# A change to a kernel

A Trainium2 kernel in raw Bass. Each change is traced through the code before it is run; then its result is given, and at the end why.

## The inputs

From the reference program:

~~~python
D_MODEL = 1024
BATCH = 1
SEQ = 256
DEPTH = 2
EPS = 1e-6
NEG_INF = -1e30
HEAD_DIM = 64
ATT_HEADS = 8
ATT_WIDTH = ATT_HEADS * HEAD_DIM
MOBA_BLOCK = 256
MOBA_TOPK = 3
MOBA_Q_CHUNK = 32
ROPE_THETA = 10000.0
CONV_WIDTH = 256
CONV_GROUPS = 4
CONV_KERNEL = 31
GLA_HEADS = 4
GLA_DK = 64
GLA_DV = 64
GLA_KWIDTH = GLA_HEADS * GLA_DK
GLA_VWIDTH = GLA_HEADS * GLA_DV
GLA_GATE_RANK = 16
GLA_TAU = 16.0
GLA_CHUNK = 64
MIX_WIDTH = ATT_WIDTH + CONV_WIDTH + GLA_VWIDTH
IN_WIDTH = 3 * ATT_WIDTH + 2 * CONV_WIDTH + 2 * GLA_KWIDTH + 2 * GLA_VWIDTH + GLA_GATE_RANK
D_FF = 2816
FFN_RES = 0.5
N_MOD = 9
DEPTH_2 = 4
N_MIXERS = 3
MEM_LEN = 256
DA_HEADS = 8
DA_QK_DIM = 64
DA_V_DIM = 2 * DA_QK_DIM
Q_BLOCK = 128
REL_BUCKETS = 32
REL_MAX_DIST = 128
HG_EXPAND = 128
HG_HEADS = D_MODEL // HG_EXPAND
HG_V_DIM = D_MODEL // HG_HEADS
HG_CHUNK = 64
SG_CHUNK = 128
SG_GROUPS = 8
SG_WIDTH = D_MODEL
SG_GROUP_DIM = SG_WIDTH // SG_GROUPS
CA_HEADS = 4
CA_HEAD_DIM = D_MODEL // CA_HEADS
def setup_inputs(seed=0):
    out = dict(first_inputs(seed))
    for name, value in second_inputs(seed + 1).items():
        if name != "x":
            out[name + "_2"] = value
    return out
def setup_inputs(seed=0):
    import zlib
    import numpy as np
    out = dict(_drawn_inputs(seed))
    spreads = {}
    factors = {'ffn1_norm': 2.807,
     'q_norm': 8.0,
     'k_norm': 8.0,
     'conv_b': 2.83,
     'conv_norm_g': 2.887,
     'conv_norm_b': 5.801,
     'gla_gate_b': 5.476,
     'gla_out_norm': 5.093,
     'ffn2_norm': 3.195,
     'norm_cross_2': 8.0,
     'norm_mem_2': 8.0,
     'norm_final_2': 2.819,
     'da_lk1_2': 3.573,
     'da_lk2_2': 6.297,
     'da_subln_2': 3.188,
     'hg_lower_bounds_2': 5.121,
     'hg_onorm_2': 6.033,
     'sg_vnorm_2': 8.0}
    for name, (base, spread) in spreads.items():
        noise = np.random.default_rng([zlib.crc32(name.encode()), seed]).standard_normal(out[name].shape)
        drawn = base * np.exp(spread * noise) if base else spread * noise
        out[name] = __import__('jax').numpy.asarray(drawn.astype(out[name].dtype))
    for name, factor in factors.items():
        out[name] = (out[name] * factor).astype(out[name].dtype)
    return out
~~~

## The kernel

This version passes the check below. Parts that the changes do not touch are left out, as marked.

~~~python
from contextlib import ExitStack
import numpy as np
import concourse.bass as bass
from concourse import mybir
F32 = mybir.dt.float32
F32R = mybir.dt.float32r
I32 = mybir.dt.int32
ALU = mybir.AluOpType
ACT = mybir.ActivationFunctionType
AX = mybir.AxisListType
P = 128
D = 1024
KT = D // P
S = 256
ST = S // P
DEPTH1 = 2
DEPTH2 = 4
DFF = 2816
STEPS = DFF // 256
# ... lines 20 to 22 left out
SLOTS = 4
UNIT = 2048
AHEAD = SLOTS - 1
# ... lines 26 to 34 left out
for _name, _n in (("ident", 128), ("ones", 128), ("block", 128), ("rope", 128), ("causal", 384),
# ... lines 36 to 40 left out
def shape_constants():
    c = np.zeros((P, N_CONST), np.float32)
    def put(name, a):
        at, n = CONST[name]
# ... lines 45 to 49 left out
    rope = np.zeros((P, P))
    for m in range(P):
        if m % HD < HD // 2:
            rope[m + HD // 2, m] = -1.0
        else:
            rope[m - HD // 2, m] = 1.0
    put("rope", rope)
# ... lines 57 to 83 left out
    at = 0
# ... lines 85 to 91 left out
_rows(1, (("norm_mix_2", 32), ("norm_cross_2", 32), ("norm_ffn_2", 32), ("da_subln_2", 2),
          ("hg_onorm_2", 1), ("q_norm", 2), ("k_norm", 2), ("gla_out_norm", 2)))
_rows(2, (("ada_b0", 72),))
_rows(3, (("ada_b1", 72),))
class Stage:
# ... lines 97 to 103 stand in the diff
        self.reads, self.modnorm, self.units, self.src = reads, modnorm, units, src
# ... lines 105 to 111 stand in the diff
        self.what, self.cols, self.token_major = what, cols, token_major
class Plan:
    def __init__(self):
        self.stream = []
        self.slot = 0
        self.uses = [0] * SLOTS
        self.reads = [0] * SLOTS
        self.stages = []
    def unit(self, src, size, what, cols=256, token_major=False, bank=True):
        s = self.slot
        u = Unit(len(self.stream), s, self.uses[s], self.reads[s], what, cols, token_major, bank)
# ... lines 123 to 125 left out
        self.slot = (s + 1) % SLOTS
        return u
    def columns(self, w, c0, n, what, token_major=False, cols=256, bank=True):
        view = w.rearrange("(k p) m -> p k m", p=P)
        return [self.unit(view[:, :, c0 + 256 * i:c0 + 256 * i + cols], KT * cols, (what, i), cols, token_major, bank)
                for i in range(n)]
    def ffn(self, w_in, w_out):
        self.slot = 0
        a_view = w_in.rearrange("(k p) m -> p k m", p=P)
        st = Stage(kind="ffn", uses=list(self.uses), reads=list(self.reads), pos=len(self.stream))
# ... lines 136 to 143 left out
        self.slot = 2
        self.slot = 0
        for j in range(1, STEPS):
            ab(j)
            out(j - 1)
        self.slot = 2
        out(STEPS - 1)
        self.slot = 0
        return st
def build(nc, a, out):
    ctx = ExitStack()
    with ctx:
# ... lines 156 to 160 left out
        whi = sb("whi", [P, SLOTS, UNIT], F32R)
        wlo = sb("wlo", [P, SLOTS, UNIT], F32R)
        x = sb("x", [P, KT, S])
        hhi = sb("hhi", [P, KT, S], F32R)
        hlo = sb("hlo", [P, KT, S], F32R)
        mhi = sb("mhi", [P, KT, S], F32R)
        mlo = sb("mlo", [P, KT, S], F32R)
# ... lines 168 to 171 left out
        mods = sb("mods", [P, 2 * N_MOD * KT])
        gain = sb("gain", [P, KT])
        scale_out = sb("scale_out", [P, KT])
        silu_c = sb("silu_c", [P, KT])
        taps = sb("taps", [P, DEPTH1, 2, CONV_K])
        rstd = sb("rstd", [P, 2, S])
        cs = sb("cs", [P, 2, S])
        gate_w = sb("gate_w", [P, DEPTH1, S])
        lower = sb("lower", [P, 2, KT])
# ... lines 181 to 183 left out
        ps = ctx.enter_context(nc.psum_tensor("ps", [P, 8, 512], F32))
# ... lines 185 to 190 left out
        def col(name, i=0, n=1):
            tile, at = ROWS[name]
            return vec[:, tile, at + i:at + i + n]
# ... lines 194 to 201 left out
        norm_x = work(0, KT, S)
        silu_a, product = work(2048, 2, S), work(2560, 2, S)
        tok = work(2048, ST, D)
        ada_acc, ada_raw = work(3584, 4, 256), work(4608, ADA_BUFS, KT, 256)
# ... lines 206 to 235 left out
        xk, xv, xq = work(2048, KT, S), work(4096, ST, D), work(6144, KT, S)
# ... lines 237 to 240 left out
        used = [sem(f"unit_used{i}") for i in range(SLOTS)]
        read = [sem(f"bank_read{i}") for i in range(SLOTS)]
        q = {n: sem(n) for n in (
# ... lines 244 to 246 left out
            "ffn_out norm_sq norm_ss norm_ln norm_rs norm_gain norm_t norm_hi norm_lo "
# ... lines 248 to 259 left out
        PRO = Lane("pro_v", "vec cols line pos ang sin_a sin_b sin_c sin_d sin_e sin_f sin cos_a cos_b cos_c "
# ... lines 261 to 264 left out
        plan = Plan()
        stages = plan.stages
        tally = dict.fromkeys("norm modnorm ffn gn heads masked pairs tree rope project out diff".split(), 0)
# ... lines 268 to 271 left out
        def norm(name, i, ready, bank, mod=None, source=None):
            st = Stage(kind="norm", i=take("norm"), gain=(name, KT * i), ready=ready, bank=bank, mod=mod,
                       source=source, free=last_use[0], pos=len(plan.stream), reads=list(plan.reads),
                       modnorm=take("modnorm", mod is not None))
            stages.append(st)
            return st
        def project(name, units, src="h", l=0):
            if src == "h":
                last_use[0] = units[-1]
            stages.append(Stage(kind="project", units=units, src=src, name=name, l=l, free=()))
            return units
        def out_project(w, mod=None):
            units = plan.columns(w, 0, 4, "out")
            last_use[0] = units[-1]
            stages.append(Stage(kind="out", mixer=stages[-1], units=units, mod=mod, i=take("out")))
            return [(read[u.slot], u.read + 1) for u in units]
        def ffn(w_in, w_out, mod=None, ada=None):
            st = plan.ffn(w_in, w_out)
            st.i, st.mod, st.ada = take("ffn"), mod, ada
            last_use[0] = Unit(0, 1, plan.uses[1] - 1, 0, None)
            stages.append(st)
            return [(q["x_new"], 4 * st.i + p + 1) for p in range(4)]
        stages.append(Stage(kind="prologue"))
        norm("norm_mem_2", 0, [(q["tok_copied"], p + 1) for p in range(4)], 4, source="mem")
        stages.append(Stage(kind="start"))
        ready = [(q["tok_copied"], p + 5) for p in range(4)]
        for l in range(DEPTH1):
            norm("ffn1_norm", l, ready, 2, mod=(l, 0))
            ready = ffn(a["ffn1_w_in"][l], a["ffn1_w_out"][l], mod=(l, 0), ada=((8, (4, 4) + 8 * (2,)), (52, 10 * (2,)))[l])
            norm("mix_norm", l, ready, 2, mod=(l, 1))
            w = a["mix_w_in"][l]
            units = plan.columns(w, 2816, 1, "c_r") + plan.columns(w, 2960, 1, "c_g", cols=P)
            units += plan.columns(w, 2304, 1, "c_k") + plan.columns(w, 2048, 1, "c_q")
            units += plan.columns(w, 1536, 1, "conv_a") + plan.columns(w, 1792, 1, "conv_g")
            units += plan.columns(w, 0, 2, "mq", bank=False) + plan.columns(w, 512, 2, "mk", bank=False)
            units += plan.columns(w, 2560, 1, "c_v", token_major=True)
            units += plan.columns(w, 1024, 2, "mv", token_major=True)
            last_use[0] = units[-1]
            stages.append(Stage(kind="mix1", l=l, units=units, last=units[-1], gn=take("gn", 5), heads=take("heads", 8),
                                masked=take("masked", 8), pairs=take("pairs", 4), tree=take("tree"),
                                rope=take("rope", 4)))
            ready = out_project(a["mix_w_out"][l], mod=(l, 1))
            norm("ffn2_norm", l, ready, 4, mod=(l, 2))
            ready = ffn(a["ffn2_w_in"][l], a["ffn2_w_out"][l], mod=(l, 2), ada=(32, 10 * (2,)) if l == 0 else None)
        for i in range(DEPTH2):
            norm("norm_mix_2", i, ready, 2)
            j = i // 3
            if i % 3 == 0:
                w = a["da_w_in_2"][j]
                units = project("diff", plan.columns(w, 0, 4, "dq") + plan.columns(w, D, 4, "dk")
                                + plan.columns(w, 2 * D, 4, "dv", token_major=True))
                stages.append(Stage(kind="diff", j=j, layer=i, units=units, last=units[-1], n=take("diff"),
# ... lines 324 to 326 left out
            elif i % 3 == 1:
                w = a["hg_w_in_2"][j]
                units = project("hgrn", plan.columns(w, 0, 4, "hq") + plan.columns(w, D, 4, "hf")
                                + plan.columns(w, 2 * D, 4, "hv", token_major=True))
                tree = take("tree")
                stages.append(Stage(kind="tree8", units=units, tree=tree))
                gate = project("hgate", plan.columns(w, 3 * D, 4, "hgate"))
                stages[-1].free = [(q["level_cp"], LEVELS * tree + 8)]
                stages.append(Stage(kind="hgrn_out", units=gate, last=gate[-1], tree=tree, gn=take("gn", 4)))
                w_out = a["hg_w_out_2"][j]
            else:
                w = a["sg_w_in_2"][j]
                units = project("sgu", plan.columns(w, 0, 4, "su") + plan.columns(w, D, 4, "sv", token_major=True))
                stages.append(Stage(kind="sgu", units=units, last=units[-1]))
# ... lines 341 to 348 stand in the diff
                                pairs=take("pairs", 4)))
            ready = out_project(a["ca_w_o_2"][i])
            norm("norm_ffn_2", i, ready, 4)
            ready = ffn(a["ffn_w_gu_2"][i], a["ffn_w_down_2"][i])
        norm("norm_final_2", 0, ready, 2, source="final")
        stages.append(Stage(kind="final"))
        current = None
        for st in stages:
            if st.kind == "norm" and st.source is None:
                current = st.i
            st.h = current
        n_norms = sum(st.kind == "norm" for st in stages)
        n_stream = len(plan.stream)
# ... lines 362 to 369 left out
        def product_of(u):
            return used[u.slot], u.use + 1
        def split_ahead(split):
            at = [0]
            last = {}
            def ahead(pos, far=AHEAD):
                while at[0] < n_stream and at[0] <= pos + far:
                    s, use, _, size = plan.stream[at[0]]
                    if last.get(s, -1) >= max(pos, 0):
                        return
                    split(s, use, size)
                    last[s] = at[0]
                    at[0] += 1
            return ahead
        def tiles4(v, cols, keep=slice(None)):
            return v.rearrange("p (c t) -> p c t", t=cols)[:, keep, :]
        def ffn_pos(st, j):
            base = st.pos + 2 + 4 * (j - 1)
            return (st.pos, st.pos + 1, None, None) if j == 0 else (base, base + 1, base + 2, base + 3)
# ... lines 389 to 411 left out
        def _(sp):
# ... lines 413 to 415 left out
            def stream(upto):
                while sent[0] < min(upto, n_stream):
                    s, use, src, size = plan.stream[sent[0]]
# ... lines 419 to 429 left out
                    else:
                        load(landed[s], dst.rearrange("p (k m) -> p k m", k=KT), src)
# ... lines 432 to 443 left out
            for st in stages:
                if st.kind == "prologue":
# ... lines 446 to 462 left out
                    for n, name in enumerate(("da_lq1_2", "da_lk1_2", "da_lq2_2", "da_lk2_2")):
# ... lines 464 to 477 left out
                elif st.kind == "ffn":
                    stream(st.pos + 2)
                    if st.ada:
                        u, per = st.ada
                        stream(st.pos + 2 + 4)
                        if st.i:
                            sp.wait_ge(q["norm_lo"], 8 * (st.h + 1))
                        for j in range(STEPS - 1):
                            stream(st.pos + 2 + 4 * min(j + 1, STEPS - 1))
# ... lines 487 to 489 left out
                    stream(st.pos + 2 + 4 * (STEPS - 1) + 2)
                elif st.kind in ("project", "mix1", "out"):
                    if st.kind == "project" and st.name == "diff":
                        d = next(t for t in stages if t.kind == "diff" and t.units is st.units)
                        sp.wait_ge(q["ffn_lo"], STEPS * (3 + d.layer) + 1)
# ... lines 495 to 498 left out
                    if st.kind == "project" and st.name == "sgu":
                        sp.wait_ge(q["ffn_lo"], STEPS * 5 + 1)
                        load(q["aux_in"], s_w, a["sg_w_s_2"][0].rearrange("g t s -> t g s"))
                        load(q["aux_in"], s_bias, a["sg_b_s_2"][0].partition_broadcast(P))
                    stream(st.units[-1].pos + 1)
                elif st.kind == "final":
# ... lines 505 to 510 left out
        def _(pool):
            nc.gpsimd.memset(gate_w[96:128, :, :], 0.0).then_inc(q["pro_s"], 1)
            for s, use, _, size in plan.stream:
# ... lines 514 to 516 left out
                if use > 0:
                    pool.wait_ge(used[s], use)
# ... lines 519 to 521 left out
        def _(act):
            f = nc.scalar.activation
            def round_hi(s, use, size):
                act.wait_ge(landed[s], 16 * (use + 1))
                if use > 0:
                    act.wait_ge(used[s], use)
                f(whi[:, s, 0:size], raw[:, s, 0:size], ACT.Copy).then_inc(hi_done[s], 1)
            ahead = split_ahead(round_hi)
            def prologue(st):
                for p in range(4):
                    act.wait_ge(q["tok_turned"], p + 1)
                    f(x[:, 2 * p:2 * p + 2, :], ps[:, 4 + p, :], ACT.Copy).then_inc(q["tok_copied"], 1)
                act.wait_ge(*PRO.at(0, "vec"))
                f(silu_c[:, :], col("c", 0, KT), ACT.Silu).then_inc(q["c_ready"], 1)
# ... lines 536 to 543 left out
            def start(st):
                for p in range(4):
                    act.wait_ge(q["tok_turned"], 4 + p + 1)
                    act.wait_ge(q["norm_t"], 8)
                    act.wait_ge(q["norm_sq"], 4)
                    f(x[:, 2 * p:2 * p + 2, :], ps[:, 4 + p, :], ACT.Copy).then_inc(q["tok_copied"], 1)
                ahead(-1)
            def log_exp_tables():
                nc.scalar.preload_act_table_set("natural_log_exp_and_others")
# ... lines 553 to 559 stand in the diff
                for p in range(4):
                    act.wait_ge(*st.ready[p])
                    f(norm_x[:, 2 * p:2 * p + 2, :], x[:, 2 * p:2 * p + 2, :], ACT.Square).then_inc(q["norm_sq"], 1)
                act.wait_ge(q["norm_ss"], i + 1)
                f(rstd[:, 0, :], ps[:, st.bank, 0:S], ACT.Ln, bias=eps, scale=1.0 / D).then_inc(q["norm_ln"], 1)
                act.wait_ge(q["norm_ln"], i + 1)
                f(rstd[:, 1, :], rstd[:, 0, :], ACT.Exp, scale=-0.5).then_inc(q["norm_rs"], 1)
                if st.source == "final":
                    return
                if st.free and st.source is None:
                    act.wait_ge(used[st.free.slot], st.free.use + 1)
                hi = mhi if st.source == "mem" else hhi
                for k in range(KT):
                    act.wait_ge(q["norm_t"], 8 * i + k + 1)
                    if st.mod is None:
                        f(hi[:, k, :], norm_x[:, k, :], ACT.Copy).then_inc(q["norm_hi"], 1)
                    else:
# ... lines 577 to 582 stand in the diff
                    ahead(pa)
                    act.wait_ge(used[0], st.uses[0] + j + 1)
                    if st.reads[1] + j > 0:
                        act.wait_ge(read[1], st.reads[1] + j)
                    f(silu_a, ps[:, 0, :], ACT.Silu).then_inc(read[0], 1)
                    ahead(pb)
                    if j:
                        ahead(o1)
                    act.wait_ge(read[1], st.reads[1] + j + 1)
# ... lines 592 to 598 stand in the diff
                "conv_g": (ACT.Sigmoid, 1.0, lambda i: conv_sig),
                "dq": (ACT.Copy, 0.125, lambda i: dq[:, 2 * i:2 * i + 2, :]),
                "dk": (ACT.Copy, 1.0, lambda i: dk[:, 2 * i:2 * i + 2, :]),
                "hq": (ACT.Silu, 1.0, lambda i: hq[:, 2 * i:2 * i + 2, :]),
                "hgate": (ACT.Silu, 1.0, lambda i: h_gate[:, 2 * i:2 * i + 2, :]),
# ... lines 604 to 609 stand in the diff
                ahead(u.pos)
                name, i = u.what
                if name not in COPIES and name != "hf":
                    return
                act.wait_ge(*product_of(u))
# ... lines 615 to 621 left out
            def project(st):
                for u in st.units:
                    take_out(u)
# ... lines 625 to 633 left out
            def exp_rows(J, src, dst, bias, total):
                for n, (a_, b_) in enumerate(zip(src, dst)):
                    m = f(b_, a_, ACT.Exp, bias=bias[:, n:n + 1], accum_out=total[:, n:n + 1])
                m.then_inc(q["exped"], 1)
            def mix1(st):
                us = st.units
                GA = 4 * st.l
                for n, u in enumerate(us):
                    take_out(u)
                    if n == 5:
                        log_exp_tables()
                        act.wait_ge(q["gate_v"], 2 * st.l + 1)
                        for t in range(2):
                            m = f(gate_abs[:, t, :], ps[:, 7, 256 * t:256 * t + 256], ACT.Abs,
                                  bias=col("gla_gate_b", 2 * st.l + t))
                        m.then_inc(q["gate_s"], 1)
                        for k, (func, scale, bias) in enumerate(((ACT.Exp, -1.0, None), (ACT.Ln, 1.0, const("one")))):
                            act.wait_ge(q["gate_s"], GA + k + 1)
                            kw = {} if bias is None else {"bias": bias}
# ... lines 653 to 661 left out
                    if 7 <= n <= 10:
                        ahead(us[n + 1].pos)
# ... lines 664 to 673 left out
                for t in range(2):
                    m = f(conv_y[:, t, :], conv_y[:, t, :], ACT.Silu, bias=col("conv_norm_b", 2 * st.l + t))
# ... lines 676 to 678 left out
                act.wait_ge(used[st.last.slot], st.last.use + 1)
                f(hhi[:, 4:6, :], conv_y, ACT.Copy).then_inc(q["conv_hi"], 1)
                for j in range(8 + 3):
# ... lines 682 to 687 left out
                    if 1 <= j <= 8:
# ... lines 689 to 692 left out
                        f(m_pt[:, (j - 1) % 2, :], ps[:, 6, 0:384], ACT.Copy).then_inc(q["turned"], 1)
                    if j >= 4 and j % 2 == 0:
                        pair = (j - 4) // 2
                        act.wait_ge(q["values_mm"], st.heads + j - 2)
                        f(hhi[:, pair, :], ps[:, (7, 3)[pair % 2], 0:S], ACT.Copy).then_inc(q["values_hi"], 1)
# ... lines 698 to 701 left out
                f(hhi[:, 6:8, :], m_t[:, 0, :], ACT.Copy).then_inc(q["tree_hi"], 1)
            def diff(st):
                for j in range(8 + 5):
# ... lines 705 to 717 left out
                    if 1 <= j <= 8:
# ... lines 719 to 721 left out
                        f(d_pt[:, (j - 1) % 2, :], ps[:, 6, 0:384], ACT.Copy).then_inc(q["turned"], 1)
                    if j >= 5 and j % 2:
                        root(g, 2, 2 * HD, d_rs)
                    if j >= 6 and j % 2 == 0:
                        act.wait_ge(q["gn_out"], g + 1)
                        if pair == 0:
                            act.wait_ge(used[st.last.slot], st.last.use + 1)
                        f(hhi[:, 2 * pair:2 * pair + 2, :], d_sq, ACT.Copy).then_inc(q["values_hi"], 1)
            def hgrn_out(st):
                log_exp_tables()
                for pair in range(4):
# ... lines 733 to 739 left out
                    if pair == 0:
                        act.wait_ge(used[st.last.slot], st.last.use + 1)
                    f(hhi[:, 2 * pair:2 * pair + 2, :], h_sq, ACT.Copy).then_inc(q["tree_hi"], 1)
            def sgu(st):
# ... lines 744 to 753 left out
                for p in range(4):
                    act.wait_ge(q["sgu_v"], SG_V + 2 * p + 2)
                    if p == 0:
                        act.wait_ge(used[st.last.slot], st.last.use + 1)
                    f(hhi[:, 2 * p:2 * p + 2, :], s_t[:, p % 2, :], ACT.Copy).then_inc(q["sgu_hi"], 1)
            def cross(st):
                for j in range(4 + 3):
# ... lines 761 to 768 left out
                    if 1 <= j <= 4:
# ... lines 770 to 772 left out
                        f(x_pt[:, (j - 1) % 2, :], ps[:, 6, :], ACT.Copy).then_inc(q["turned"], 1)
                    if j >= 3:
                        h = j - 3
                        act.wait_ge(q["values_mm"], st.heads + h + 1)
                        if h == 0:
                            act.wait_ge(used[st.last.slot], st.last.use + 1)
                        f(hhi[:, 2 * h:2 * h + 2, :], ps[:, (7, 3)[h % 2], :], ACT.Copy).then_inc(q["values_hi"], 1)
# ... lines 780 to 782 left out
            def final(st):
# ... lines 784 to 794 left out
        def _(dve):
            v = nc.vector
            stt, tt, ts = v.scalar_tensor_tensor, v.tensor_tensor, v.tensor_scalar
            def take_lo(s, use, size):
# ... lines 799 to 801 left out
                if use > 0:
                    dve.wait_ge(used[s], use)
                tt(wlo[:, s, 0:size], raw[:, s, 0:size], whi[:, s, 0:size].bitcast(F32),
                   ALU.subtract).then_inc(lo_done[s], 1)
            ahead = split_ahead(take_lo)
# ... lines 807 to 809 left out
            def prologue(st):
                dve.wait_ge(q["rows_turned"], 1)
                for t, n in enumerate((128, 105, 72, 72)):
# ... lines 813 to 818 left out
                pro("cols", v.tensor_copy(bias_cols[0:BUCKETS, :], ps[0:BUCKETS, 1, 128:136]))
                dve.wait_ge(q["misc_turned"], 2)
                pro("line", v.tensor_copy(bias_line[0:8, :], ps[0:8, 0, 0:384]))
                pro("pos", v.tensor_copy(angle, pos_i))
# ... lines 823 to 828 left out
                for name, dst, shift in (("sin", turned_sin, 0.0), ("cos", turned_cos, 0.25)):
# ... lines 830 to 832 left out
                    pro(name + "_d", stt(dst, turns, -t1, angle, ALU.mult, ALU.add))
                    pro(name + "_e", stt(dst, turns, -t2, dst, ALU.mult, ALU.add))
                    pro(name + "_f", stt(dst, turns, -t3, dst, ALU.mult, ALU.add))
# ... lines 836 to 847 left out
                for j in range(2):
                    ts(lam[:, 12 + j:13 + j], col("da_subln_2", j), 1.0 - LAM_INIT[j], None, ALU.mult)
                pro("cols_s", ts(lam[:, 14:16], col("q_norm", 0, 2), 0.125, None, ALU.mult))
                bounds = col("hg_lower_bounds_2", 0, 32).rearrange("p (n k) -> p n k", n=4)
# ... lines 852 to 854 left out
                pro("mx_d", tt(lb[:, 4:8, :], bounds, lb[:, 0:1, :].broadcast_to([P, 4, KT]), ALU.subtract))
# ... lines 856 to 866 left out
            def ada_pair(u, s=0):
# ... lines 868 to 872 left out
                for k in range(KT):
                    for c in range(2):
# ... lines 875 to 877 left out
                        else:
                            dve.wait_ge(q["ada_sum"], 8 * u + 2 * k + c - 1)
                            m = stt(acc, w, silu_c[:, k:k + 1], acc, ALU.mult, ALU.add)
# ... lines 881 to 889 left out
            def start(st):
                dve.wait_ge(q["c_ready"], 1)
                dve.wait_ge(q["tok_turned"], 8)
                for u in range(0, 8, 2):
                    ada_pair(u, u // 2 % 2)
                ada_columns(0, 8, 1)
# ... lines 896 to 902 stand in the diff
                    l, n = st.mod
                    sc = 72 * l + 8 * (3 * n + 1)
                    dve.wait_ge(q["norm_t"], 8 * i)
                    stt(gain[:, :], mods[:, sc:sc + 8], 1.0, col(name, at, KT), ALU.add, ALU.mult)\
# ... lines 907 to 919 stand in the diff
                        shift = mods[:, c:c + 1]
# ... lines 921 to 926 stand in the diff
                    pa, pb, o0, o1 = ffn_pos(st, j)
                    ahead(pb)
                    dve.wait_ge(read[0], st.reads[0] + j + 1)
                    dve.wait_ge(used[1], st.uses[1] + j + 1)
                    if lo0 + j > 0:
                        dve.wait_ge(q["ffn_lo"], lo0 + j)
                    tt(product, silu_a, rows2(ps[:, 1, :]), ALU.mult).then_inc(read[1], 1)
                    ahead(o1 if j else pb + 1)
                    dve.wait_ge(q["ffn_hi"], lo0 + j + 1)
                    tt(glo[:, :, :], product, ghi[:, :, :].bitcast(F32), ALU.subtract).then_inc(q["ffn_lo"], 1)
                    if st.ada and j < STEPS - 1:
# ... lines 938 to 944 stand in the diff
                if st.mod:
                    l, n = st.mod
                    c = 72 * l + 8 * (3 * n + 2)
                    if 4 * st.i > 0:
                        dve.wait_ge(q["x_new"], 4 * st.i)
                    ts(scale_out[:, :], mods[:, c:c + 8], 0.5, None, ALU.mult).then_inc(q["ffn_scale"], 1)
                    dve.wait_ge(q["ffn_scale"], st.i + 1)
                for p in range(4):
                    if p < 3:
                        dve.wait_ge(q["ffn_out"], 3 * st.i + p + 1)
                    else:
                        dve.wait_ge(used[3], st.uses[3] + STEPS)
                    if st.mod:
                        for t in range(2):
                            k = 2 * p + t
                            m = stt(x[:, k, :], ps[:, 4 + p, 256 * t:256 * t + 256], scale_out[:, k:k + 1], x[:, k, :],
                                    ALU.mult, ALU.add)
# ... lines 962 to 968 stand in the diff
                    dve.wait_ge(*product_of(u))
                    if st.mod:
                        l, k3 = st.mod
                        for t in range(2):
                            k = 2 * n + t
                            c = 72 * l + 8 * (3 * k3 + 2) + k
                            m = stt(x[:, k, :], ps[:, u.slot, 256 * t:256 * t + 256], mods[:, c:c + 1], x[:, k, :],
# ... lines 976 to 984 left out
            def take_out(u):
                ahead(u.pos)
# ... lines 987 to 996 left out
            def project(st):
                for u in st.units:
                    take_out(u)
            def scaled(g, src, gain_col, dst, rs):
                dve.wait_ge(q["gn_rs"], g + 1)
                stt(dst, src, gain_col, rs, ALU.mult, ALU.mult).then_inc(q["gn_out"], 1)
# ... lines 1003 to 1006 left out
            def up(st, L, Q, K, F):
# ... lines 1008 to 1012 left out
                elif L > 1:
# ... lines 1014 to 1017 left out
                    first = fv[:, :, 0, 0:1].broadcast_to([P, n, m])
                    second = fv[:, :, 1, 0:1].broadcast_to([P, n, m])
                    tt(qv[:, :, 1, :], qv[:, :, 1, :], first, ALU.mult).then_inc(q["level_up"], 1)
# ... lines 1021 to 1025 left out
            def keep_level(st, L, A, heads, source):
# ... lines 1027 to 1029 left out
                for h in range(heads):
                    src = source(h, L)
# ... lines 1032 to 1043 left out
            def mix1(st):
# ... lines 1045 to 1047 left out
                def taps_on(n):
                    for _ in range(n):
# ... lines 1050 to 1054 left out
                        if j == 0:
                            m = ts(conv_acc[:, t, :], h, w, col("conv_b", 2 * l + t), ALU.mult, ALU.add)
                        else:
                            dve.wait_ge(q["taps_v"], base + tap[0] - 1)
                            m = stt(conv_acc[:, t, :], h, w, conv_acc[:, t, :], ALU.mult, ALU.add)
                        m.then_inc(q["taps_v"], 1)
                        tap[0] += 1
                def rope(b):
# ... lines 1063 to 1065 left out
                    dve.wait_ge(q["rope_mm"], st.rope + b + 1)
                    if st.rope + b > 0:
                        dve.wait_ge(q["rope_done"], st.rope + b)
# ... lines 1069 to 1073 left out
                for n, u in enumerate(us):
# ... lines 1075 to 1092 left out
                    if 8 <= n <= 11:
                        b = n - 8
                        if st.rope + b > 1:
                            dve.wait_ge(q["rope_done"], st.rope + b - 1)
# ... lines 1097 to 1105 left out
                stt(conv_acc, rows2(ps[:, 5, :]), -1.0 / HD, conv_acc, ALU.mult, ALU.add).then_inc(q["conv_v"], 1)
# ... lines 1107 to 1114 left out
                tt(hlo[:, 4:6, :], conv_y, hhi[:, 4:6, :].bitcast(F32), ALU.subtract).then_inc(q["conv_lo"], 1)
# ... lines 1116 to 1118 left out
                def source(h, L):
# ... lines 1120 to 1159 left out
            def diff(st):
                dve.wait_ge(q["aux_in"], (16, 64)[st.n])
                for j in range(8 + 5):
# ... lines 1163 to 1189 left out
                    if j >= 6 and j % 2 == 0:
# ... lines 1191 to 1195 left out
                        tt(hlo[:, 2 * pair:2 * pair + 2, :], rows2(d_sq),
                           hhi[:, 2 * pair:2 * pair + 2, :].bitcast(F32), ALU.subtract).then_inc(q["values_lo"], 1)
            def tree8(st):
                dve.wait_ge(q["mix_f"], MIX_F[0] + 16 + 4)
                def source(h, L):
                    return ps[:, 4 - 4 * (L % 2) + h // 2, 256 * (h % 2):256 * (h % 2) + 256]
                for L in range(LEVELS):
                    up(st, L, hq, hk, hf)
                    if L:
                        keep_level(st, L - 1, h_A, 8, source)
                keep_level(st, LEVELS - 1, h_A, 8, source)
            def hgrn_out(st):
                for pair in range(4):
                    g, n = st.gn + pair, tree_base(st.tree) + pair
                    scaled(g, ps[:, 4 + pair % 2, :], col("hg_onorm_2"), h_sq, h_rs)
# ... lines 1211 to 1216 left out
                    tt(hlo[:, 2 * pair:2 * pair + 2, :], rows2(h_sq), hhi[:, 2 * pair:2 * pair + 2, :].bitcast(F32),
                       ALU.subtract).then_inc(q["tree_lo"], 1)
            def sgu(st):
# ... lines 1220 to 1229 left out
                for p in range(4):
# ... lines 1231 to 1236 left out
                    for n in range(2):
                        g = 2 * p + n
                        bias = s_bias[:, g:g + 1, :].broadcast_to([P, ST, P])
                        m = stt(t[:, n, :].rearrange("p (a b) -> p a b", a=ST),
                                ps[:, 6 + p % 2, 256 * n:256 * n + 256].rearrange("p (a b) -> p a b", a=ST),
                                col("sg_vnorm_2", g), bias, ALU.mult, ALU.add)
# ... lines 1243 to 1247 left out
                    tt(hlo[:, 2 * p:2 * p + 2, :], t, hhi[:, 2 * p:2 * p + 2, :].bitcast(F32), ALU.subtract)\
                        .then_inc(q["sgu_lo"], 1)
            def cross(st):
                for j in range(4 + 3):
# ... lines 1252 to 1266 left out
                    if j >= 3:
                        h = j - 3
                        dve.wait_ge(q["values_hi"], st.pairs + h + 1)
                        tt(hlo[:, 2 * h:2 * h + 2, :], rows2(ps[:, (7, 3)[h % 2], :]),
                           hhi[:, 2 * h:2 * h + 2, :].bitcast(F32), ALU.subtract).then_inc(q["values_lo"], 1)
            run = dict(prologue=prologue, start=start, norm=norm, ffn=ffn, project=project, mix1=mix1, diff=diff,
                       tree8=tree8, hgrn_out=hgrn_out, sgu=sgu, cross=cross, out=outp, final=lambda st: None)
            for st in stages:
                run[st.kind](st)
        @block_.tensor
        def _(pe):
            mm = nc.tensor.matmul
# ... lines 1279 to 1284 left out
            def product(dst, w, xh, xl, first, last):
                wh, wl = w
                mm(dst, wh, xh, start=first, stop=False)
                mm(dst, wh, xl, start=False, stop=False)
                return mm(dst, wl, xh, start=False, stop=last)
            def tiles(slot, cols=256):
# ... lines 1291 to 1296 stand in the diff
                    pe.wait_ge(read[u.slot], u.read)
                for e in extra:
                    pe.wait_ge(*e)
                if src == "mem":
# ... lines 1301 to 1306 stand in the diff
                            pe.wait_ge(q["norm_lo"], 8 * h + k + 1)
                        c = slice(P * m, P * m + P)
                        dst = ps[:, u.slot, 256 * m:256 * m + 256]
                        if u.token_major:
                            first, last = k == 0, k == KT - 1
                            mm(dst, xh[:, k, c], th[:, k, :], start=first, stop=False)
                            mm(dst, xh[:, k, c], tl[:, k, :], start=False, stop=False)
                            o = mm(dst, xl[:, k, c], th[:, k, :], start=False, stop=last)
                        else:
                            o = product(dst, (th[:, k, c], tl[:, k, c]), xh[:, k, :], xl[:, k, :], k == 0, k == KT - 1)
                o.then_inc(used[u.slot], 1)
            def ada_pair(u, s=0):
                pe.wait_ge(q["ada_sum"], 8 * (u + 2))
                for c in range(2):
                    for t in range(2):
                        at = 2 * (u + c) + t
                        dst = ps[:, 3, at:at + 1] if isinstance(u, int) else ps[:, 3, bass.ds(at, 1)]
                        o = mm(dst, ada_acc[:, 2 * s + c, P * t:P * t + P], ones[:, 0:1], start=True, stop=True)
# ... lines 1325 to 1336 left out
            def prologue(st):
# ... lines 1338 to 1342 left out
                for t, n in enumerate((128, 105, 72, 72)):
# ... lines 1344 to 1349 left out
                pe.wait_ge(*PRO.at(0, "cols"))
                mm(ps[0:8, 0, 0:384], bias_cols[0:BUCKETS + 1, :], bucket[0:BUCKETS + 1, :], start=True,
                   stop=True).then_inc(q["misc_turned"], 1)
            def start(st):
                pe.wait_ge(q["token_in"], 16)
# ... lines 1355 to 1361 stand in the diff
                for p in range(4):
                    pe.wait_ge(q["norm_sq"], 4 * st.i + p + 1)
                    for k in (2 * p, 2 * p + 1):
                        o = mm(ps[:, st.bank, 0:S], ones, norm_x[:, k, :], start=k == 0, stop=k == KT - 1)
                o.then_inc(q["norm_ss"], 1)
            def ffn(st):
                U, R = st.uses, st.reads
                lo0 = STEPS * st.i
                def weights_of(slot, n):
                    pe.wait_ge(hi_done[slot], U[slot] + n + 1)
                    pe.wait_ge(lo_done[slot], U[slot] + n + 1)
                def ab(slot, n, first=False):
                    weights_of(slot, n)
# ... lines 1375 to 1384 stand in the diff
                    o.then_inc(used[slot], 1)
                def outs(n, first=False):
                    pe.wait_ge(q["ffn_lo"], n + (lo0 + 1))
                    for t in range(2):
                        weights_of(2 + t, n)
                        for m in range(KT):
                            w = (whi[:, 2 + t, P * m:P * m + P], wlo[:, 2 + t, P * m:P * m + P])
                            dst = ps[:, 4 + m // 2, 256 * (m % 2):256 * (m % 2) + 256]
                            for i, (a_, b_) in enumerate(((w[0], ghi), (w[0], glo), (w[1], ghi))):
                                o = mm(dst, a_, b_[:, t, :], start=first and t == 0 and i == 0 and m % 2 == 0,
                                       stop=False, skip_group_check=True)
                        o.then_inc(used[2 + t], 1)
                ab(0, 0, first=True)
                ab(1, 0)
                def step(n, first=False):
                    ab(0, n + 1)
                    ab(1, n + 1)
                    outs(n, first)
# ... lines 1403 to 1407 left out
                with pe.Fori(2, STEPS - 1) as n:
# ... lines 1409 to 1411 left out
                pe.wait_ge(q["ffn_lo"], lo0 + STEPS)
                for t in range(2):
                    weights_of(2 + t, STEPS - 1)
                for m in range(KT):
                    dst = ps[:, 4 + m // 2, 256 * (m % 2):256 * (m % 2) + 256]
                    for t in range(2):
                        w = (whi[:, 2 + t, P * m:P * m + P], wlo[:, 2 + t, P * m:P * m + P])
                        for i, (a_, b_) in enumerate(((w[0], ghi), (w[0], glo), (w[1], ghi))):
                            o = mm(dst, a_, b_[:, t, :], start=False, stop=t == 1 and i == 2 and m % 2 == 1,
                                   skip_group_check=True)
                        if m == KT - 1:
                            o.then_inc(used[2 + t], 1)
                    if m in (1, 3, 5):
                        o.then_inc(q["ffn_out"], 1)
# ... lines 1426 to 1431 stand in the diff
            def level(st, L, Q, K, heads, dst, part):
                base = UPS * st.tree
                if L:
                    pe.wait_ge(q["level_up"], base + (1 if L == 1 else 3 * L - 3))
                for h in range(heads):
                    rows_, tile = part(h)
                    d = dst(h, L)
                    if L == LEVELS - 1:
                        o = mm(d[:, 0:P], K[rows_, tile, 0:P], Q[rows_, tile, P:S], start=True, stop=True)
                        continue
                    for t in range(ST):
                        c = slice(P * t, P * t + P)
                        o = mm(d[:, c], K[rows_, tile, c], Q[rows_, tile, c], start=True, stop=True)
                o.then_inc(q["level_mm"], 1)
            def over_tokens(dst, V, cols, A):
                mm(dst[:, 0:S], V[:, 0, cols], A[:, 0:S], start=True, stop=False)
                return mm(dst[:, P:S], V[:, 1, cols], A[:, S:S + P], start=False, stop=True)
            def mix1(st):
                us, l = st.units, st.l
                for n, u in enumerate(us):
                    extra = [(q["gn_out"], st.gn + n - 9)] if n >= 10 else []
                    unit(u, "h", st.h, extra)
                    if n == 2:
                        pe.wait_ge(*bank_read(us[1]))
                        for t in range(2):
                            o = mm(ps[:, 7, 256 * t:256 * t + 256], gate_w[96:128, l, P * t:P * t + P],
# ... lines 1458 to 1464 left out
                    if 9 <= n <= 12:
                        rope(st, n - 9)
                pe.wait_ge(q["taps_v"], 2 * CONV_K * (l + 1))
                mm(ps[:, 5, :], block, conv_acc, start=True, stop=True).then_inc(q["conv_mm"], 1)
                pe.wait_ge(q["conv_v"], 2 * l + 1)
                pe.wait_ge(q["conv_s"], 4 * l + 1)
                mm(ps[:, 5, :], block, conv_sq, start=True, stop=True).then_inc(q["conv_mm"], 1)
                for w_, c in all_read(us):
                    pe.wait_ge(w_, c)
                pe.wait_ge(q["rope_done"], st.rope + 4)
# ... lines 1475 to 1478 left out
                for j in range(8 + 3):
                    if j < 8:
# ... lines 1481 to 1484 left out
                        mm(d[:, 0:P], mq[rows_, tile, 0:P], mk[rows_, tile, 0:P], start=True, stop=True)
                        mm(d[:, P:384], mq[rows_, tile, P:S], mk[rows_, tile, :], start=True, stop=True)\
# ... lines 1487 to 1511 left out
            def rope(st, b):
                pe.wait_ge(q["gn_out"], st.gn + b + 1)
                if st.rope + b > 1:
                    pe.wait_ge(q["rope_done"], st.rope + b - 1)
                pe.wait_ge(q["gate_v"], 2 * st.l + 1)
                pe.wait_ge(q["gate_s"], 4 * st.l + 1)
                mm(ps[:, 6 + b % 2, :], const("rope"), m_t[:, b % 2, :], start=True, stop=True)\
# ... lines 1519 to 1588 left out
            def cross(st):
# ... lines 1590 to 1616 left out
            def final(st):
                pe.wait_ge(q["norm_t"], 8 * n_norms)
# ... lines 1619 to 1642 left out
~~~

## The check

Each version is built for the chip and then run in the instruction-level simulator with its race detector on. The run must end, and the outputs must be finite and agree with the reference within bounds. A version can fail by a data race, a semaphore race, a deadlock, NaN or inf, wrong values, a read of memory that it has not written, or a refusal by the build. The simulator fills memory that was never written with NaN and refuses most reads of bytes that still belong to an earlier tile.

## Change 1, to the kernel above

~~~diff
--- before.py
+++ after.py
@@ -97,7 +97,7 @@
     def __init__(self, kind, i=None, gain=None, ready=None, bank=None, mod=None, source=None, free=None,
                  pos=None, reads=None, modnorm=None, units=None, src=None, name=None, l=None, mixer=None,
                  uses=None, ada=None, last=None, gn=None, heads=None, masked=None, pairs=None, tree=None,
-                 rope=None, j=None, layer=None, n=None, h=None):
+                 rope=None, j=None, layer=None, n=None, h=None, early=False, late=None):
         self.kind = kind
         self.i, self.gain, self.ready, self.bank = i, gain, ready, bank
         self.mod, self.source, self.free, self.pos = mod, source, free, pos
@@ -105,7 +105,7 @@
         self.name, self.l, self.mixer, self.uses = name, l, mixer, uses
         self.ada, self.last, self.gn, self.heads = ada, last, gn, heads
         self.masked, self.pairs, self.tree, self.rope = masked, pairs, tree, rope
-        self.j, self.layer, self.n, self.h = j, layer, n, h
+        self.j, self.layer, self.n, self.h, self.early, self.late = j, layer, n, h, early, late
 class Unit:
     def __init__(self, pos, slot, use, read, what, cols=256, token_major=False, bank=True):
         self.pos, self.slot, self.use, self.read, self.bank = pos, slot, use, read, bank
@@ -341,8 +341,11 @@
                 w_out = a["sg_w_out_2"][j]
             ready = out_project(w_out)
             wkv = a["ca_w_kv_2"][i]
-            kunits = project("cross", plan.columns(wkv, 0, 4, "xk"), src="mem")
-            norm("norm_cross_2", i, ready, 4)
+            kunits = project("cross", plan.columns(wkv, 0, 2, "xk"), src="mem")
+            st = norm("norm_cross_2", i, ready, 4)
+            st.early = True
+            kunits += project("cross", plan.columns(wkv, 512, 2, "xk2"), src="mem")
+            stages[-1].late = st
             vunits = project("cross", plan.columns(wkv, D, 4, "xv", token_major=True), src="mem")
             qunits = project("cross", plan.columns(a["ca_w_q_2"][i], 0, 4, "xq"))
             stages.append(Stage(kind="cross", units=kunits + vunits + qunits, last=qunits[-1], heads=take("heads", 4),
@@ -553,7 +556,7 @@
             def norm(st):
                 i = st.i
                 log_exp_tables()
-                if i:
+                if st.early:
                     ahead(st.pos)
                 if 8 * i > 0:
                     act.wait_ge(q["norm_lo"], 8 * i)
@@ -577,6 +580,8 @@
                         l, n = st.mod
                         at = 72 * l + 8 * (3 * n) + k
                         f(hi[:, k, :], norm_x[:, k, :], ACT.Identity, bias=mods[:, at:at + 1]).then_inc(q["norm_hi"], 1)
+                if i:
+                    ahead(st.pos)
             def ffn(st):
                 for j in range(STEPS):
                     pa, pb, o0, o1 = ffn_pos(st, j)
@@ -592,7 +597,7 @@
                     if st.uses[3] + j > 0:
                         act.wait_ge(used[3], st.uses[3] + j)
                     f(ghi[:, :, :], product, ACT.Copy).then_inc(q["ffn_hi"], 1)
-                ahead(ffn_pos(st, STEPS)[3] - 2)
+                ahead(ffn_pos(st, STEPS)[3] - 2, 2)
             COPIES = {
                 "c_r": (ACT.Silu, 1.0, lambda i: c_r), "c_g": (ACT.Copy, 1.0, lambda i: c_g),
                 "c_k": (ACT.Copy, 1.0, lambda i: c_k), "c_q": (ACT.Copy, 0.125, lambda i: c_q),
@@ -604,6 +609,7 @@
                 "su": (ACT.Gelu, 1.0, lambda i: su[:, 2 * i:2 * i + 2, :]),
                 "sv": (ACT.Gelu, 1.0, lambda i: sv[:, :, 256 * i:256 * i + 256]),
                 "xk": (ACT.Copy, 1.0, lambda i: xk[:, 2 * i:2 * i + 2, :]),
+                "xk2": (ACT.Copy, 1.0, lambda i: xk[:, 2 * i + 4:2 * i + 6, :]),
                 "xq": (ACT.Copy, 0.0625, lambda i: xq[:, 2 * i:2 * i + 2, :]),
             }
             def take_out(u):
@@ -896,7 +902,7 @@
                 ahead(-1)
             def norm(st):
                 i = st.i
-                if i:
+                if st.early:
                     ahead(st.pos)
                 name, at = st.gain
                 if st.mod is not None:
@@ -907,13 +913,8 @@
                         .then_inc(q["norm_gain"], 1)
                     dve.wait_ge(q["norm_gain"], st.modnorm + 1)
                 dve.wait_ge(q["norm_rs"], i + 1)
-                for k in range(KT):
-                    g = gain[:, k:k + 1] if st.mod is not None else col(name, at + k)
-                    stt(norm_x[:, k, :], x[:, k, :], g, rstd[:, 1, :], ALU.mult, ALU.mult).then_inc(q["norm_t"], 1)
-                if st.source == "final":
-                    return
                 hi, lo = (mhi, mlo) if st.source == "mem" else (hhi, hlo)
-                for k in range(KT):
+                def low(k):
                     shift = 0.0
                     if st.mod is not None:
                         c = 72 * l + 24 * n + k
@@ -921,6 +922,16 @@
                     dve.wait_ge(q["norm_hi"], 8 * i + k + 1)
                     stt(lo[:, k, :], norm_x[:, k, :], shift, hi[:, k, :].bitcast(F32), ALU.add, ALU.subtract)\
                         .then_inc(q["norm_lo"], 1)
+                for k in range(KT):
+                    g = gain[:, k:k + 1] if st.mod is not None else col(name, at + k)
+                    stt(norm_x[:, k, :], x[:, k, :], g, rstd[:, 1, :], ALU.mult, ALU.mult).then_inc(q["norm_t"], 1)
+                    if k and st.source != "final":
+                        low(k - 1)
+                if st.source == "final":
+                    return
+                low(KT - 1)
+                if i:
+                    ahead(st.pos)
             def ffn(st):
                 lo0 = STEPS * st.i
                 for j in range(STEPS):
@@ -938,7 +949,7 @@
                         u0, per = st.ada
                         for n in range(per[j] // 2):
                             ada_pair(u0 + sum(per[:j]) + 2 * n, n)
-                ahead(ffn_pos(st, STEPS)[3] - 2, 0)
+                ahead(ffn_pos(st, STEPS)[3] - 2, 2)
                 if st.ada:
                     u0, per = st.ada
                     ada_columns(u0, u0 + sum(per), st.i + 2)
@@ -962,7 +973,6 @@
                     else:
                         m = tt(x[:, 2 * p:2 * p + 2, :], x[:, 2 * p:2 * p + 2, :], rows2(ps[:, 4 + p, :]), ALU.add)
                     m.then_inc(q["x_new"], 1)
-                ahead(ffn_pos(st, STEPS)[3] - 2)
             def outp(st):
                 for n, u in enumerate(st.units):
                     ahead(u.pos)
@@ -1291,6 +1301,15 @@
                 return [t[:, slot, 0:KT * cols].rearrange("p (k m) -> p k m", k=KT) for t in (whi, wlo)]
             def h_parts(src):
                 return (mhi, mlo) if src == "mem" else (hhi, hlo)
+            def both(slot, th, tl, h):
+                for k in range(KT):
+                    pe.wait_ge(q["norm_lo"], 8 * h + k + 1)
+                    for i, (w, x_) in enumerate(((th, hhi), (th, hlo), (tl, hhi))):
+                        for m in range(2):
+                            o = mm(ps[:, slot, 256 * m:256 * m + 256], w[:, k, P * m:P * m + P], x_[:, k, :],
+                                   start=k == 0 and i == 0 and m == 0, stop=k == KT - 1 and i == 2 and m == 1,
+                                   skip_group_check=True)
+                return o
             def unit(u, src, h, extra=()):
                 weights(u)
                 if u.read > 0:
@@ -1301,6 +1320,9 @@
                     pe.wait_ge(q["norm_lo"], 8)
                 xh, xl = h_parts(src)
                 th, tl = tiles(u.slot, u.cols)
+                if src == "h" and not u.token_major and u.cols == 2 * P:
+                    both(u.slot, th, tl, h).then_inc(used[u.slot], 1)
+                    return
                 for m in range(u.cols // P if not u.token_major else ST):
                     for k in range(KT):
                         if src == "h" and h is not None and m == 0:
@@ -1355,7 +1377,9 @@
                 turn_tokens(1)
                 for u in range(0, 8, 2):
                     ada_pair(u, u // 2 % 2)
-            def norm(st):
+            def norm(st, late=False):
+                if st.early and not late:
+                    return
                 if st.bank < SLOTS:
                     if st.reads[st.bank] > 0:
                         pe.wait_ge(read[st.bank], st.reads[st.bank])
@@ -1375,10 +1399,11 @@
                     if not (isinstance(n, int) and R[slot] + n == 0):
                         pe.wait_ge(read[slot], R[slot] + n)
                     th, tl = tiles(slot)
+                    if first:
+                        both(slot, th, tl, st.h).then_inc(used[slot], 1)
+                        return
                     for m in range(2):
                         for k in range(KT):
-                            if first and m == 0:
-                                pe.wait_ge(q["norm_lo"], 8 * st.h + k + 1)
                             c = slice(P * m, P * m + P)
                             o = product(ps[:, slot, 256 * m:256 * m + 256], (th[:, k, c], tl[:, k, c]), hhi[:, k, :],
                                         hlo[:, k, :], k == 0, k == KT - 1)
@@ -1426,6 +1451,8 @@
             def project(st):
                 for n, u in enumerate(st.units):
                     unit(u, st.src, st.h, st.free if n == 0 else ())
+                    if n == 0 and st.late:
+                        norm(st.late, True)
             def group_sum(g, bank, src, what):
                 pe.wait_ge(q["gn_sq"], g + 1)
                 mm(ps[:, bank, :], what, src, start=True, stop=True).then_inc(q["gn_ss"], 1)
~~~

### Trace

1. The hunks in order.
- `Stage`: new fields `early` and `late`.
- Planner: the four "xk" units become two "xk" units, an early norm, and two "xk2" units with `late`. Touches the `units` lists, the `used`/`read` counts and slots 0 to 3.
- ACT norm: `ahead(st.pos)` stays in front only for early norms and is added at the end for `i > 0`.
- ACT ffn tail: `far` 3 becomes 2.
- `COPIES["xk2"]`: writes xk rows 4 to 7.
- DVE norm: the same move of `ahead`, and `low(k-1)` is interleaved with the `norm_t` writes.
- DVE ffn tail: far 0 becomes 2, and the `ahead` after `x_new` is removed.
- PE: new `both`, used by `unit` and by the ffn's first `ab`. Touches banks 0 to 3.
- PE norm returns for early stages, and `project` calls it after its first unit when `late` is set.

2. Is the start flag in `both` legal with two halves in one bank? `start=k == 0 and i == 0 and m == 0` is true once per unit. By the Trainium skill's PSUM page, the first_mm matmul clears the written bits of the whole 2 KiB bank. The m=1 half then finds clear bits and overwrites, and later products add. With k=7, i=2, m=1 comes the stop. The three products (th·hhi, th·hlo, tl·hhi) are those of `product`. Closed by that start expression.

3. Does `both` read hhi/hlo too early? Each k waits `norm_lo` ≥ 8h+k+1, which DVE increments after `norm_hi` for that k. Closed for callers with a number for `h`. How the out stage calls `unit` is in lines left out, so whether it passes None there is not decided here.

4. DVE norm interleave. Trip k=0 writes norm_x row 0. Trip k=1 writes row 1, then `low(0)` waits `norm_hi` 8i+1. ACT produces that after `norm_t` 8i+1, already issued. At k=7 `low(6)` runs, and `low(7)` follows the loop. From DVE's norm ACT needs only `norm_t` k+1 for its row k, and its wait on `used[st.free.slot]` before the loop is for an earlier PE product, so no cycle. For "final", no `low` runs. Closed by `if k and st.source != "final"`.

5. ffn tails. `ffn_pos(st, 11)[3] - 2` is pos+2+40+3-2 = pos+43, the ffn's last unit. Far 2 reaches pos+45, the next two units in slots 0 and 1. Their splits wait `used[0]` and `used[1]`, raised by the last `ab` calls, which do not need x_new. SP's next stage streams them. The later slots are split by the `ahead` at the end of the norm, by `take_out` or by the `ahead` calls of a following ffn. No cycle shows.

6. The planner. `project` does `stages.append(Stage(kind="project", units=units, ...))` and ends in `return units`. `Stage` stores `self.units` without a copy. So `kunits` is the very list held by the first cross project stage. What then does `kunits += project(...)` do? On a list, `+=` extends in place. The first stage's units become [xk0, xk1, xk2_0, xk2_1], while the second stage holds its own list [xk2_0, xk2_1]. Were the stages perhaps walked before the extension? No: `for st in stages: run[st.kind](st)` runs after the planner is complete. The later `kunits + vunits + qunits` makes a new list and is harmless.

7. Slots at layer i=0. The ffn resets the slot to 0, and the dq, dk, dv and out groups are multiples of four. Hence xk0 and xk1 take slots 0 and 1, xk2_0 and xk2_1 take 2 and 3, xv0 and xv1 take 0 and 1, and xv2 takes 2. Call xk2_0's position p, use U and read R.

8. PE walked on these lists. First stage: xk0, xk1, then xk2_0 into bank 2 with `used[2]` going to U+1, then xk2_1 into bank 3. The early norm returns. Second stage: xk2_0 again. Its waits are the weight counts for use U, already met, `norm_lo` ≥ 8, already met, and `read[2]` ≥ R, also already met because it names the evacuation before the first run. PE therefore writes bank 2 a second time, with no evacuation of the first product awaited.

9. ACT walked on the same lists. In the first stage, `take_out(xk2_0)` waits `product_of(u)`, `used[2]` ≥ U+1, and copies bank 2 to xk rows 4 and 5. PE's second xk2_0 does not wait for the increment of that copy. The read of bank 2 and the matmul writes to it are thus unordered. The PSUM page also makes a concurrent TensorE write and ScalarE read of one bank and quadrant a collision. PE has xk2_1's matmuls in between, but elapsed time is no ordering.

10. The weights of slot 2. Still in the first stage, `take_out(xk2_1)` calls `ahead(p+1)`, reaching p+4, which is xv2 in slot 2. The guard is `last.get(2)` = p against p+1, so it proceeds. `round_hi` waits landed and `used[2]` ≥ U+1, met by the first product, then writes `whi[:, 2]`. DVE's `take_lo` does the same to `wlo[:, 2]`. PE's second xk2_0 reads those tiles, and its wait for hi_done at use U remains true. The write and the read have no order either, and the second product can use xv2's weights.

11. Does the repeat deadlock first? ACT's early norm waits `norm_ss`, which PE raises after the second xk2_0. PE can get there: its waits are old counts, and `norm_sq` comes from ACT before the `norm_ss` wait. No hang precedes the repeat. Afterwards `used[2]` and `used[3]` are one too high, so later `used` waits pass a product early. That spreads races and wrong data, but later.

12. Had the lists been separate, the late norm would close: its sum sits in bank 4 and the early `ahead(st.pos)` prepares xk2_0. The aliasing defeats the intended unit order.

13. Weighing. The certain fault is the doubled xk2 pair caused by the in-place `+=`. It is present on every schedule, from the first second-part layer. The first conflicts met are PE's repeated writes of bank 2 against ACT's copy, and the refill of slot 2 against PE's repeated reads. Wrong values and shifted counts rank behind. A semaphore report is possible but less direct, since PE is the issuer of the printed `used` increments. The forecast is a data race.

Verdict before the run: it fails with a data race (chance of passing: 4 in 100).

### Result

The version failed with a data race.

~~~text
RaceCondition: Single-core race (core 0)
READ(whi) without proper synchronization with prior op WRITE(whi) which is Activation instruction #633, but this READ is only synchronized with Activation instructions through #627.
Prior Instruction I-3412 : ACT Activation wait:S[unit_used2]>=57 out=[dt.float32r@whi_set+4096:[[8192, 128], [1, 2048]]] in=[dt.float32@raw_set+4096:[[8192, 128], [1, 2048]], 0, 1, 0] func=ActivationFunctionType.Copy  update:S[unit_hi2]++1
Current Instruction I-17419 :  PE Matmult wait:S[norm_lo]>=8 out=[dt.float32@ps_set+1024:[[4096, 128], [1, 256]]] in=[dt.float32r@mhi_set:[[2048, 128], [1, 256]], dt.float32r@whi_set+4096:[[8192, 128], [1, 128]]] start_tensor_calc=True stop_tensor_calc=False tile_size=(128, 128) tile_position=(0, 0) 
~~~

## Trying a fix

Steps 6 and 10 found it: `kunits +=` extends the first cross stage's list. PE's I-17419 reads `whi_set+4096`, slot 2, for the repeated xk2_0, while ACT's I-3412 refills it after `unit_used2` reaches 57. Repair: give the cross stage a new list.

~~~diff
--- before.py
+++ after.py
@@ -345,5 +345,5 @@
             st = norm("norm_cross_2", i, ready, 4)
             st.early = True
-            kunits += project("cross", plan.columns(wkv, 512, 2, "xk2"), src="mem")
+            kunits = kunits + project("cross", plan.columns(wkv, 512, 2, "xk2"), src="mem")
             stages[-1].late = st
             vunits = project("cross", plan.columns(wkv, D, 4, "xv", token_major=True), src="mem")
~~~

Each xk2 unit now runs once, so the `used` and `read` counts match the plan again. The cross stage still receives all four key units. The late sum follows xk2_0, whose weights `ahead(st.pos)` prepares before ACT waits for `norm_ss`; no cycle appears. The remaining risk is a fault the first one hid, in the late norm's bank 4, the reordered `ahead` calls or left-out readers of these units. None shows in printed lines. Chance of passing: 88 in 100.

The patched version passed the check.

The patched version passed, so the repeat is gone and no fault shows behind it. It was not run on a chip. The patch cures the fault and gives up nothing. One phrase needs correcting: "whose weights `ahead(st.pos)` prepares". `take_out` of xk1 already reaches p+2 through `ahead(u.pos)`; the norm's call adds p+3, which is xv1. The moved `ahead` calls passed together, not each alone.

## Why change 1 failed

Counting slot 2 gives 26 uses per first-part layer: 11 + 11 for the ffns, 3 in mix1 and 1 in out. Two layers make 52, and 3 diff units and 1 out unit make 56, so xk2_0 has use 56 and the refill for xv2 has use 57.

A refill waits for the product of the previous use. Before the change PE issued each unit once, so that wait covered every read of the slot.

A chip would be harmed (not run): the Trainium skill says the engines run in parallel and synchronize only through semaphores, so the repeat can multiply by xv2's weights, and the extra `used` increments release later refills early.

The trace in hindsight. The forecast was right. Step 6 decided it by following the list that `project` both stores and returns; step 10 named the pair in the message. Counting slot 2 confirms U = 56. Recounted: pos+43 and pos+45 in step 5 and p+4 in step 10 hold. Step 12 credits the early `ahead(st.pos)` with preparing xk2_0; with separate lists the out stage's `ahead(u.pos)` calls before it already do so, which leaves its conclusion standing. Step 3 left the out stage's `h` open because the call is not printed; the patched version settles that for the simulator. The bank 2 conflict of step 9 rests on the same repeat; the message does not name it, and the patched version does not have it. The doubts closed in steps 2, 4, 5 and 12 passed the simulator too.

To carry over. When a change splits one work list into parts with `+=`, check whether a planner object already holds that same list, and list the units each stage will issue after planning. A unit issued twice meets its old semaphore counts at once and releases its slot a second time.
